# A change to a kernel

A Trainium2 kernel in raw Bass. Each change is traced through the code before it is run; then its result is given, and at the end why.

## The inputs

From the reference program:

~~~python
D_MODEL = 1024
BATCH = 1
SEQ = 512
DEPTH = 2
MEM_LEN = 256
EPS = 1e-6
N_EVEN = (DEPTH + 1) // 2
N_ODD = DEPTH // 2
HEAD_DIM = 64
SWA_Q_HEADS = (D_MODEL // 2) // HEAD_DIM
SWA_KV_HEADS = SWA_Q_HEADS // 4
WINDOW = 128
SWA_Q_COLS = SWA_Q_HEADS * HEAD_DIM
SWA_KV_COLS = SWA_KV_HEADS * HEAD_DIM
SWA_COLS = SWA_Q_COLS + 2 * SWA_KV_COLS
RWKV_HEADS = (D_MODEL // 2) // HEAD_DIM
RWKV_WIDTH = RWKV_HEADS * HEAD_DIM
RWKV_DECAY_RANK = 64
RWKV_A_RANK = 64
RWKV_GATE_RANK = 128
RWKV_COLS = 3 * RWKV_WIDTH + RWKV_DECAY_RANK + RWKV_A_RANK + RWKV_GATE_RANK
RWKV_LN_EPS = 64e-5
EVEN_IN_COLS = SWA_COLS + RWKV_COLS
EVEN_MIX_WIDTH = SWA_Q_COLS + RWKV_WIDTH
GLA_HEADS = 4
GLA_KEY_WIDTH = D_MODEL // 2
GLA_VAL_WIDTH = D_MODEL
GLA_DK = GLA_KEY_WIDTH // GLA_HEADS
GLA_DV = GLA_VAL_WIDTH // GLA_HEADS
GLA_GATE_RANK = 16
GLA_GATE_NORM = 16.0
GLA_CHUNK = 64
ODD_IN_COLS = 2 * GLA_KEY_WIDTH + 2 * GLA_VAL_WIDTH + GLA_GATE_RANK
XA_HEADS = 4
XA_HEAD_DIM = 128
~~~

The reference program's inputs, by name, type and shape:

~~~text
x: float32 [1, 512, 1024]
mem: float32 [1, 256, 1024]
norm_mix: float32 [2, 1024]
norm_xattn: float32 [2, 1024]
norm_moe: float32 [2, 1024]
norm_final: float32 [1024]
ev_w_in: float32 [1, 1024, 2560]
ev_sinks: float32 [1, 8]
ev_mu: float32 [1, 1792]
ev_w0: float32 [1, 512]
ev_w2: float32 [1, 64, 512]
ev_a0: float32 [1, 512]
ev_a2: float32 [1, 64, 512]
ev_g2: float32 [1, 128, 512]
ev_k_k: float32 [1, 512]
ev_k_a: float32 [1, 512]
ev_r_k: float32 [1, 8, 64]
ev_lnx_w: float32 [1, 512]
ev_lnx_b: float32 [1, 512]
ev_w_out: float32 [1, 1024, 1024]
od_w_in: float32 [1, 1024, 3088]
od_gate_up: float32 [1, 16, 512]
od_gate_b: float32 [1, 512]
od_onorm: float32 [1, 256]
od_w_out: float32 [1, 1024, 1024]
mem_norm: float32 [1024]
mem_wk: float32 [1024, 512]
mem_wv: float32 [1024, 512]
xa_wq: float32 [2, 1024, 512]
xa_wo: float32 [2, 512, 1024]
moe_w_group: float32 [2, 1024, 4]
moe_b_group: float32 [2, 4]
moe_w_expert: float32 [2, 1024, 32]
moe_b_expert: float32 [2, 32]
moe_w1: float32 [2, 32, 1024, 512]
moe_w3: float32 [2, 32, 1024, 512]
moe_w2: float32 [2, 32, 512, 1024]
~~~

## The kernel

This version passes the check below. Parts that the changes do not touch are left out, as marked.

~~~python
from contextlib import ExitStack
import concourse.bass as bass
from concourse import mybir
from concourse.alu_op_type import AluOpType as ALU
F32 = mybir.dt.float32
I32 = mybir.dt.int32
U32 = mybir.dt.uint32
ACT = mybir.ActivationFunctionType
AX = mybir.AxisListType
P = 128
SEQ, D, MEM = 512, 1024, 256
KD = D // P
TT = SEQ // P
MT = MEM // P
HD = 64
CH = 128
NCH = SEQ // CH
LEVELS = 7
EPS = 1e-6
GN_EPS = 64e-5
DECAY = 0.6065306597126334
GATE_NORM = 16.0
NEG = -1e30
NG, NE, NX = 4, 8, 32
NR = NG + NX
BLK = 64
NBLK = 52
NPAIR = NBLK // 2
MAX_TRIPS = 24
FF = 512
PARAMS = {}
NPAR = 0
for _name, _n in (("norm_mix", 16), ("norm_xattn", 16), ("norm_moe", 16), ("norm_final", 8), ("mem_norm", 8),
                  ("ev_mu", 14), ("ev_w0", 4), ("ev_a0", 4), ("ev_k_k", 4), ("ev_k_a", 4), ("ev_r_k", 4),
                  ("ev_lnx_w", 4), ("ev_lnx_b", 4), ("od_gate_b", 4), ("od_onorm", 2)):
    PARAMS[_name] = (NPAR, _n)
    NPAR += _n
LOADS = [("ev_q", 2), ("ev_kvx", 0), ("ev_r", 1), ("ev_k", 2), ("ev_v", 0), ("ev_o0", 1), ("ev_o1", 2),
# ... lines 39 to 42 left out
DMAS_OF = {"ev_q": 16, "ev_kvx": 2, "ev_o0": 3, "ev_o1": 3}
DONE = {"ev_q": ("proj_done", 4), "ev_kvx": ("proj_done", 8), "ev_r": ("proj_done", 12), "ev_k": ("proj_done", 16),
# ... lines 45 to 49 left out
PLAN_V = 5
def use_of(name):
    slot, loaded, former = dict(LOADS)[name], 0, None
    for n, sl in LOADS:
        if sl == slot:
            loaded += 16 * DMAS_OF.get(n, 1)
            if n == name:
                return slot, loaded, former
            former = DONE[n]
class Steps:
    def __init__(self, eng, sem):
        self.eng, self.sem, self.n, self.base = eng, sem, 0, 0
    def did(self, ins):
        ins.then_inc(self.sem, 1)
        self.n += 1
    def settle(self):
        self.eng.wait_ge(self.sem, self.base + self.n)
    def then(self, ins):
        self.did(ins)
        self.settle()
    def enter(self, i, per):
        self.outer, self.per = self.base + self.n, per
        self.base, self.n = i * per + self.outer, 0
    def leave(self, trips):
        assert self.n == self.per, (self.n, self.per)
        self.base, self.n = 0, self.outer + trips * self.per
def halves(ap, l):
    blocks = ap.rearrange("p (b h w) -> p b h w", h=2, w=1 << l)
    return blocks[:, :, 0, :], blocks[:, :, 1, :]
def trunk(nc, a, hrows, out):
    with ExitStack() as ctx:
        KB = 1024
        cursor = [16512]
        def sb(name, shape, dt=F32, at=None):
            size = 4
            for n in shape[1:]:
                size *= n
            if at is None:
                at = cursor[0]
                cursor[0] += -(-size // 32) * 32
            return nc.alloc_sbuf_tensor_at(name, shape, dt, offset=at, align_bytes=4)
        XT = sb("XT", [P, KD, SEQ])
        HT_AT = cursor[0]
        HT = sb("HT", [P, KD, SEQ])
        RING = cursor[0]
        W = [sb(f"W{i}", [P, 4096]) for i in range(6)]
        W8 = [w[:, :].rearrange("p (k n) -> p k n", k=8) for w in W]
        W4 = [w[:, :].rearrange("p (k n) -> p k n", k=4) for w in W]
        WORK = cursor[0]
# ... lines 99 to 112 left out
        def col(name, k):
            c = PARAMS[name][0] + k
            return par[:, c:c + 1]
# ... lines 116 to 124 left out
        SO = sb("SO", [P, 4, SEQ], at=WORK + 48 * KB)
# ... lines 126 to 133 left out
        sp = sb("sp", [P, 8, 2 * P], at=S3 + 16 * KB)
        spT = sb("spT", [P, 16 * P], at=S3 + 24 * KB)
        AR = sb("AR", [P, 4, 2, CH], at=S3)
        BT = sb("BT", [P, 4, CH], at=S3 + 4 * KB)
        KT = sb("KT", [P, 4, CH], at=S3 + 6 * KB)
        TOK = sb("TOK", [P, 4, 512], at=S3 + 8 * KB)
        MA = sb("MA", [P, 4, 2, 2, CH], at=S3 + 16 * KB)
        MK = sb("MK", [P, 4, 2, 2, CH], at=S3 + 24 * KB)
        XI = [sb(f"XI{r}", [P, 4, CH], at=S3 + (32 + 8 * r) * KB) for r in range(2)]
        XJ = [sb(f"XJ{r}", [P, 4, CH], at=S3 + (34 + 8 * r) * KB) for r in range(2)]
        TL = [sb(f"TL{r}", [P, 4, CH], at=S3 + (36 + 8 * r) * KB) for r in range(2)]
        UL = [sb(f"UL{r}", [P, 4, CH], at=S3 + (38 + 8 * r) * KB) for r in range(2)]
        AKV = sb("AKV", [P, 512], at=HT_AT)
        WT = sb("WT", [P, 4, CH], at=HT_AT + 2 * KB)
        Us = sb("Us", [P, 4, 2, HD], at=HT_AT + 4 * KB)
        CS = sb("CS", [P, 4, CH], at=HT_AT + 6 * KB)
# ... lines 150 to 153 left out
        VC = sb("VC", [P, 4, CH], at=WORK + 68 * KB)
# ... lines 155 to 159 left out
        smx = small[:, 3, :]
        snm = small[:, 4, :]
        ses = small[:, 5, :]
        sden = small[:, 6, :]
        srec = small[:, 7, :]
# ... lines 165 to 185 left out
        mkT = sb("mkT", [P, 4, MEM], at=WORK + 64 * KB)
# ... lines 187 to 190 left out
        xq = sb("xq", [P, 4, SEQ], at=WORK + 24 * KB)
        xo = sb("xo", [P, 4, SEQ], at=WORK + 32 * KB)
        xp = sb("xp", [P, 2, 4, MEM], at=WORK + 40 * KB)
# ... lines 194 to 217 left out
        nb = sb("nb", [P, NX], at=M1 + 2176)
# ... lines 219 to 226 left out
        nit = sb("nit", [P, 2], I32, at=M1 + 2752)
        nitf = sb("nitf", [P, 2], at=M1 + 2760)
        bei = sb("bei", [P, NBLK], I32, at=M1 + 2816)
# ... lines 230 to 248 left out
        act_ = [sb(f"act{b}", [P, 4, BLK], at=M3 + 18 * KB + KB * b) for b in range(2)]
        spread = sb("spread", [P, SEQ], at=M3 + 20 * KB)
        osb = sb("osb", [P, TT, D], at=WORK)
        ps = ctx.enter_context(nc.psum_tensor("ps", [P, 8, 512], F32))
        s = {n: ctx.enter_context(nc.semaphore(n)) for n in (
# ... lines 254 to 265 left out
        w_loaded = [ctx.enter_context(nc.semaphore(f"w_loaded{i}")) for i in range(3)]
        w13_in, w2_in = ([ctx.enter_context(nc.semaphore(f"{n}{b}")) for b in range(2)] for n in ("w13_in", "w2_in"))
        block = ctx.enter_context(nc.Block())
        @block.sync
        def _(sp):
# ... lines 271 to 293 left out
            def load(name):
                slot, _, former = use_of(name)
                if former:
                    sp.wait_ge(s[former[0]], former[1])
                for dst, src in sources[name]:
                    if len(dst.shape) == 3 and len(src.shape) == 2:
                        src = src.rearrange("(k p) n -> p k n", p=P)
                    sp.dma_start(dst, src).then_inc(w_loaded[slot], 16)
            def experts(L, pairs):
                before = pairs * 2
                sp.wait_ge(s["plan_v"], PLAN_V * (L + 1))
                trips = sp.value_load(nit[0:1, 0:1], min_val=1, max_val=MAX_TRIPS)
                sp.wait_ge(s["hh_done"], before + (L + 2))
                sp.sem_inc(s["go"], 1)
                with sp.Fori(0, trips) as i:
                    for b in range(2):
                        n = i * 2 + b
                        e = sp.value_load(bei[0:1, bass.ds(n, 1)], min_val=0, max_val=NX - 1)
                        w1, w3, w2 = (a[k][L][bass.ds(e, 1)][0].rearrange("(k p) n -> p k n", p=P) for k in ("moe_w1", "moe_w3", "moe_w2"))
                        sp.wait_ge(s["hh_done"], n + (before + L + 1))
                        sp.dma_start(W8[3 * b], w1).then_inc(w13_in[b], 16)
                        sp.dma_start(W8[3 * b + 1], w3).then_inc(w13_in[b], 16)
                        sp.wait_ge(s["y_done"], n + (before + L + 1))
                        sp.dma_start(W4[3 * b + 2], w2).then_inc(w2_in[b], 16)
                return trips
            for i, (name, _) in enumerate(LOADS[:LAYER0_LOADS]):
                load(name)
            pairs = experts(0, 0)
            sp.wait_ge(s["y_done"], pairs * 2 + 2)
            for name, _ in LOADS[LAYER0_LOADS:]:
                load(name)
            experts(1, pairs)
            dst = out[0].rearrange("(t p) d -> t p d", p=P)
            for t in range(TT):
                sp.wait_ge(s["f_taken"], t + 1)
                sp.dma_start(dst[t], osb[:, t, :]).then_inc(s["out_stored"], 16)
            sp.wait_ge(s["out_stored"], 16 * TT)
        @block.gpsimd
        def _(pool):
# ... lines 333 to 365 left out
            def even():
                with pool.Fori(0, NCH) as c:
                    pool.wait_ge(s["pre_v"], 2)
                    pool.wait_ge(s["ck_turned"], c * 4 + 1)
                    g.tensor_copy(VC[:, :, :], Vt[:, :, bass.ds(c * CH, CH)]).then_inc(s["ck_vc"], 1)
            def odd():
                with pool.Fori(0, NCH) as c:
                    pool.wait_ge(s["proj_taken"], DONE["od_v1"][1])
                    pool.wait_ge(s["ck_s"], c + NCH)
                    g.tensor_copy(gvc[:, :], gv[:, bass.ds(c, 1), :].rearrange("p a d -> p (a d)")).then_inc(s["ck_vc"], 1)
            def moe(L, pairs):
                pool.wait_ge(s["h_ready"], 8 * (4 + 3 * L))
                st.then(g.iota(io[:, :], pattern=[[1, SEQ]], base=0, channel_multiplier=0, allow_small_or_imprecise_dtypes=True))
                st.then(g.iota(io64[:, :], pattern=[[64, 8]], base=0, channel_multiplier=0, allow_small_or_imprecise_dtypes=True))
                g.iota(tokid[:, :], pattern=[[P, TT]], base=0, channel_multiplier=1,
                       allow_small_or_imprecise_dtypes=True).then_inc(s["plan_g"], 1)
                pool.wait_ge(s["plan_v"], PLAN_V * (L + 1))
                pool.wait_ge(s["h_stored"], 16 * TT * (L + 1))
                trips = pool.value_load(nit[0:1, 0:1], min_val=1, max_val=MAX_TRIPS)
                def gather(column):
                    st2.then(g.tensor_copy(idc[:, :], column))
                    pool.sem_inc(s["go"], 1)
                    g.indirect_dma_start(out=xg[:, :], out_offset=None, in_=hrows[:, :],
                                         in_offset=bass.IndirectOffsetOnAxis(ap=idc[:, :], axis=0)).then_inc(s["xg_in"], 16)
                st2 = Steps(pool, s["gb_step"])
                st2.base = pairs + L
                gather(idx[:, 0:1])
                with pool.Fori(0, trips) as i:
                    st2.enter(i, 1)
                    pool.wait_ge(s["xg_in"], (i + (pairs + L + 1)) * 16)
                    pool.wait_ge(s["xg_turned"], i + (pairs + L + 2))
                    gather(idx[:, bass.ds(i + 1, 1)])
                pool.wait_ge(s["xg_in"], (trips + 1 + pairs + L) * 16)
                pool.sem_inc(s["go"], 1)
                return trips
# ... lines 401 to 405 left out
        def _(act):
# ... lines 407 to 425 left out
            def norm(src, dst, width, early=False):
                for q in range(4):
                    if early:
                        act.wait_ge(s["xt_ready"], n["xt"] - 6 + 2 * q)
                    sc.activation(dst[:, 2 * q:2 * q + 2, :], src[:, 2 * q:2 * q + 2, :], ACT.Square).then_inc(s["sq_ready"], 1)
                n["norm"] += 1
                act.wait_ge(s["sum_ready"], n["norm"])
                if n["norm"] > 1:
                    act.wait_ge(s["h_ready"], 8 * (n["norm"] - 1))
                inverse_root(rs[:, 0:width], ps[:, 7, 0:width], D, 0).then_inc(s["rstd_ready"], 1)
            def inverse_root(dst, src, count, eps):
                st.then(sc.activation(dst, src, ACT.Ln, bias=cst[:, eps:eps + 1], scale=1.0 / count))
                return sc.activation(dst, dst, ACT.Exp, scale=-0.5)
            def take(dst, src=None, last=True, func=ACT.Copy, **k):
                act.wait_ge(s["proj_done"], n["proj"] + 1)
                if src is None:
                    src = ps[:, n["proj"] % 2, :]
                ins = sc.activation(dst, src, func, **k)
                if last:
                    ins.then_inc(s["proj_taken"], 1)
                    n["proj"] += 1
            def even():
# ... lines 448 to 453 left out
                def swa_exp(b):
                    act.wait_ge(s["sm_max"], b + 1)
                    for h in range(8):
                        sc.activation(sp[:, h, :], sp[:, h, :], ACT.Exp, bias=snm[:, h:h + 1], accum_out=sden[:, h:h + 1])
                    sc.activation(ses, ses, ACT.Exp).then_inc(s["sm_exp"], 1)
                def swa_pt(b):
                    act.wait_ge(s["sm_turned"], b + 1)
                    sc.activation(spT[:, :].rearrange("p (b n) -> p b n", b=4), ps[:, 4:8, :], ACT.Copy).then_inc(s["sm_pt"], 1)
                def swa_out(b):
                    act.wait_ge(s["sm_pv"], b + 1)
                    sc.activation(SO[:, :, b * P:b * P + P], ps[:, 2, :].rearrange("p (j q) -> p j q", j=4), ACT.Copy).then_inc(s["sm_out"], 1)
# ... lines 465 to 486 left out
                for j in range(4):
                    sc.activation(HT[:, j, :], Kt[:, j, :], ACT.Square, scale=col("ev_k_k", j)).then_inc(s["pre_a"], 1)
                act.wait_ge(s["pre_v"], 1)
                st.then(sc.activation(KKt[:, :, :], KKt[:, :, :], ACT.Ln))
                sc.activation(KKt[:, :, :], KKt[:, :, :], ACT.Exp, scale=-0.5).then_inc(s["pre_a"], 1)
                with act.Fori(0, NCH) as c:
                    act.wait_ge(s["ck_cs"], c + 1)
                    sc.activation(Ep[:, :, :], CS[:, :, :], ACT.Exp, scale=-DECAY)
                    sc.activation(Em[:, :, :], CS[:, :, :], ACT.Exp, scale=DECAY)
                    sc.activation(Epp[:, :, :], Dp[:, :, :], ACT.Exp, scale=-DECAY)
                    sc.activation(pc, mid, ACT.Exp, scale=-DECAY).then_inc(s["ck_exp"], 1)
                    for k in range(4):
                        act.wait_ge(s["ck_turned"], c * 4 + (k + 2))
# ... lines 500 to 521 left out
            def cross(L):
# ... lines 523 to 532 left out
                        take(mkT[:, j, :], ps[:, n["proj"] % 2, 0:MEM])
                    for t in range(MT):
                        take(mv[:, t, :])
                for h in range(4):
                    take(xq[:, h, :])
                off = 4 * (L + 1)
                for t in range(TT):
                    act.wait_ge(s["sm_max"], off + t + 1)
                    for h in range(4):
                        ins = sc.activation(xp[:, t % 2, h, :], ps[:, 4 + h // 2, MEM * (h % 2):MEM * (h % 2) + MEM], ACT.Exp,
                                            bias=snm[:, h:h + 1], scale=P ** -0.5, accum_out=sden[:, h:h + 1])
                    ins.then_inc(s["sm_exp"], 1)
                    act.wait_ge(s["sm_turned"], off + t + 1)
                    sc.activation(xpT[:, :, t * P:t * P + P], ps[:, 2:4, :].rearrange("p b (c q) -> p (b c) q", c=4), ACT.Copy).then_inc(s["sm_pt"], 1)
                for h in range(4):
                    act.wait_ge(s["sm_pv"], 4 + 4 * L + h + 1)
                    sc.activation(xo[:, h, :], ps[:, 4 + h, :], ACT.Copy).then_inc(s["sm_out"], 1)
                n["xt"] += 8
            def odd():
                norm(XT, HT, SEQ, early=True)
                act.dma_start(gup[:, :], a["od_gate_up"][0]).then_inc(s["gup_in"], 16)
                for t in (gq, gk):
                    for j in range(4):
                        take(t[:, j, :])
                for h in range(2):
                    for t in range(TT):
                        take(gv[:, t, 512 * h:512 * h + 512])
                take(gdT[:, :], ps[0:16, n["proj"] % 2, :])
                for j in range(4):
                    take(gl[:, j, :], func=ACT.Identity, bias=col("od_gate_b", j))
                act.wait_ge(s["proj_taken"], n["proj"])
                st.then(sc.activation(ge[:, :, :], gl[:, :, :], ACT.Abs))
                st.then(sc.activation(ge[:, :, :], ge[:, :, :], ACT.Exp, scale=-1.0))
                sc.activation(ge[:, :, :], ge[:, :, :], ACT.Ln, bias=1.0).then_inc(s["pre_a"], 1)
                for j in range(KD):
                    take(og[:, j, :], func=ACT.Silu)
                with act.Fori(0, NCH) as c:
                    act.wait_ge(s["ck_cs"], c + (NCH + 1))
                    sc.activation(gep[:, :, :], gcs[:, :, :], ACT.Exp, scale=1.0 / GATE_NORM)
                    sc.activation(gem[:, :, :], gcs[:, :, :], ACT.Exp, scale=-1.0 / GATE_NORM)
                    sc.activation(pc, mid, ACT.Exp, scale=1.0 / GATE_NORM).then_inc(s["ck_exp"], 1)
                    act.wait_ge(s["ck_turned"], c + (4 * NCH + 2))
                    sc.activation(gkt[:, :], ps[:, 0, :], ACT.Copy).then_inc(s["ck_tok"], 1)
                    act.wait_ge(s["ck_y"], c + (NCH + 1))
                    sc.activation(HT[:, :, bass.ds(c * CH, CH)], ps[:, 2:4, :].rearrange("p b (k t) -> p (b k) t", k=4),
                                  ACT.Copy).then_inc(s["ck_y_in"], 1)
                act.wait_ge(s["ck_y_in"], 2 * NCH + 1)
                act.wait_ge(s["ck_s"], 2 * NCH)
                sc.activation(gsq[:, :, :], HT[:, :, :], ACT.Square).then_inc(s["post_a"], 1)
                act.wait_ge(s["post_p"], 5)
                inverse_root(grs[:, :, :], ps[:, 4:8, :], 256, 0).then_inc(s["post_a"], 1)
                n["xt"] += 8
            def moe(L, pairs):
# ... lines 586 to 592 left out
                    act.dma_start(hrows[t * P:t * P + P, :], hk[:, t, :]).then_inc(s["h_stored"], 16)
                act.wait_ge(s["plan_v"], PLAN_V * L + 1)
                sc.activation(gex[:, :, :], gex[:, :, :], ACT.Exp).then_inc(s["plan_a"], 1)
                act.wait_ge(s["plan_v"], PLAN_V * L + 2)
                sc.activation(ee[:, :], dv[:, :], ACT.Exp).then_inc(s["plan_a"], 1)
                act.wait_ge(s["plan_v"], PLAN_V * (L + 1))
                trips = act.value_load(nit[0:1, 0:1], min_val=1, max_val=MAX_TRIPS)
                with act.Fori(0, trips) as i:
                    for b in range(2):
                        k = i * 2 + (pairs * 2 + b)
                        act.wait_ge(s["hh_done"], k + (L + 3))
                        sc.activation(hs[b][:, :], ps[:, 2 + b, :], ACT.Copy).then_inc(s["hs_in"], 1)
                        act.wait_ge(s["hs_turned"], k + 1)
                        sc.activation(sl[b][:, :, :], ps[:, 4, :].rearrange("p (f c) -> p f c", f=4)[:, :, 0:BLK], ACT.Silu).then_inc(s["sl_in"], 1)
                        act.wait_ge(s["y_done"], k + (L + 3))
                        for h in range(2):
                            ins = sc.activation(ysb[64 * b:64 * b + 64, 512 * h:512 * h + 512], ps[64 * h:64 * h + 64, 6, :], ACT.Copy)
# ... lines 610 to 623 left out
        def _(pe):
            te = nc.tensor
            n = {"proj": 0, "norm": 0, "h": 0, "xt": 8}
            def mm(o, l, r, first=True, last=True):
                return te.matmul(o, l, r, start=first, stop=last)
# ... lines 629 to 640 left out
            def norm(dst, width):
                pe.wait_ge(s["xt_ready"], n["xt"])
                if n["norm"]:
                    pe.wait_ge(s["rstd_ready"], n["norm"])
                for q in range(4):
                    pe.wait_ge(s["sq_ready"], 4 * n["norm"] + q + 1)
                    for k in (2 * q, 2 * q + 1):
                        ins = mm(ps[:, 7, 0:width], ones[:, :], dst[:, k, :], k == 0, k == KD - 1)
                ins.then_inc(s["sum_ready"], 1)
                n["norm"] += 1
            def project(o, pairs, free=None):
                if n["proj"] >= 2:
                    pe.wait_ge(s["proj_taken"], n["proj"] - 1)
                for k, (l, r) in enumerate(pairs):
                    ins = mm(o, l, r, k == 0, k == len(pairs) - 1)
                n["proj"] += 1
                ins.then_inc(s["proj_done"], 1)
            def bank():
                return ps[:, n["proj"] % 2, :]
            def weights(name):
                slot, loaded, _ = use_of(name)
                pe.wait_ge(w_loaded[slot], loaded)
                return slot
            def residual(tiles_of, count):
                for mt in range(KD):
                    if mt >= 2:
                        pe.wait_ge(s["xt_ready"], n["xt"] + mt - 1)
                    pairs = tiles_of(mt)
                    for k, (l, r) in enumerate(pairs):
                        ins = mm(ps[:, 2 + mt % 2, :], l, r, k == 0, k == len(pairs) - 1)
                    ins.then_inc(s["res_done"], 1)
                n["xt"] += 8
# ... lines 673 to 687 left out
                def scores(b):
                    pe.wait_ge(s["proj_taken"], 5 if b == 0 else 6)
                    if b:
                        pe.wait_ge(s["sm_pt"], b)
                    for j in range(4):
                        for g in range(2):
                            r = slice(64 * g, 64 * g + 64)
                            ins = mm(ps[:, 4 + 2 * g + j // 2, 256 * (j % 2):256 * (j % 2) + 256],
                                     sqT[r, j, b * P:b * P + P], skT[r, b * P:b * P + 2 * P])
                    ins.then_inc(s["sm_scored"], 1)
                def turn(b):
                    pe.wait_ge(s["sm_norm"], b + 1)
                    for i in range(16):
                        ins = te.transpose(ps[:, 4 + i // 4, P * (i % 4):P * (i % 4) + P], sp[:, i // 2, P * (i % 2):P * (i % 2) + P], ident[:, :])
                    ins.then_inc(s["sm_turned"], 1)
                def pv(b):
                    pe.wait_ge(s["sm_pt"], b + 1)
                    if b:
                        pe.wait_ge(s["sm_out"], b)
                    for j in range(4):
                        for g in range(2):
                            for half in range(2):
                                i = 2 * (4 * g + j) + half
                                ins = mm(ps[64 * g:64 * g + 64, 2, j * P:j * P + P], sv[:, b + half, 64 * g:64 * g + 64],
                                         spT[:, P * i:P * i + P], half == 0, half == 1)
                    ins.then_inc(s["sm_pv"], 1)
# ... lines 714 to 837 left out
            def cross(L):
# ... lines 839 to 855 left out
                pe.wait_ge(s["h_ready"], 8 * n["norm"])
                slot = weights(f"xq{L}")
                for h in range(4):
                    project(bank(), [(W8[slot][:, k, P * h:P * h + P], HT[:, k, :]) for k in range(KD)])
                off = 4 * (L + 1)
                pe.wait_ge(s["proj_taken"], n["proj"])
                for t in range(TT):
                    if t:
                        pe.wait_ge(s["sm_exp"], off + t)
                    for h in range(4):
                        ins = mm(ps[:, 4 + h // 2, MEM * (h % 2):MEM * (h % 2) + MEM], xq[:, h, t * P:t * P + P], mkT[:, h, :])
                    ins.then_inc(s["sm_scored"], 1)
                    pe.wait_ge(s["sm_norm"], off + t + 1)
                    if t:
                        pe.wait_ge(s["sm_pt"], off + t)
                    for i in range(8):
                        ins = te.transpose(ps[:, 2 + i // 4, P * (i % 4):P * (i % 4) + P], xp[:, t % 2, i // 2, P * (i % 2):P * (i % 2) + P], ident[:, :])
                    ins.then_inc(s["sm_turned"], 1)
                pe.wait_ge(s["sm_pt"], off + TT)
                for h in range(4):
                    for t in range(MT):
                        ins = mm(ps[:, 4 + h, :], mv[:, t, P * h:P * h + P], xpT[:, 2 * h + t, :], t == 0, t == 1)
                    ins.then_inc(s["sm_pv"], 1)
                slot = weights(f"xo{L}")
                pe.wait_ge(s["sm_out"], off + TT)
                residual(lambda mt: [(W4[slot][:, k, P * mt:P * mt + P], xo[:, k, :]) for k in range(4)], 4)
            def odd():
                norm(HT, SEQ)
                pe.wait_ge(s["h_ready"], 8 * n["norm"])
                for name in ("od_q", "od_k"):
                    slot = weights(name)
                    for j in range(4):
                        project(bank(), [(W8[slot][:, k, P * j:P * j + P], HT[:, k, :]) for k in range(KD)])
                for name in ("od_v0", "od_v1"):
                    slot = weights(name)
                    for t in range(TT):
                        project(bank(), [(HT[:, k, t * P:t * P + P], W8[slot][:, k, :]) for k in range(KD)])
                slot = weights("od_gd")
                project(ps[0:16, n["proj"] % 2, :], [(W8[slot][:, k, 0:16], HT[:, k, :]) for k in range(KD)])
                pe.wait_ge(s["gup_in"], 16)
                pe.wait_ge(s["proj_taken"], n["proj"])
                for j in range(4):
                    project(bank(), [(gup[:, P * j:P * j + P], gdT[:, :])])
                for name in ("od_og0", "od_og1"):
                    slot = weights(name)
                    for j in range(4):
                        project(bank(), [(W8[slot][:, k, P * j:P * j + P], HT[:, k, :]) for k in range(KD)])
                pe.wait_ge(s["proj_taken"], n["proj"])
                with pe.Fori(0, NCH) as c:
                    pe.wait_ge(s["ck_el"], c + (NCH + 1))
                    pe.wait_ge(s["ck_vc"], c + (NCH + 1))
                    pe.wait_ge(s["ck_y_in"], c + (NCH + 1))
                    for h in range(4):
                        ins = te.transpose(ps[:, 0, h * P:h * P + P], gkc[:, h, :], ident[:, :])
                    ins.then_inc(s["ck_turned"], 1)
                    for h in range(4):
                        ins = mm(ps[:, 1, h * P:h * P + P], gkc[:, h, :], gqc[:, h, :])
                    ins.then_inc(s["ck_mat"], 1)
                    pe.wait_ge(s["ck_masked"], c + (8 * NCH + 1))
                    for e in range(KD):
                        o = ps[:, 2 + e // 4, P * (e % 4):P * (e % 4) + P]
                        mm(o, gvc[:, e * P:e * P + P], gat[:, e // 2, :], True, False)
                        ins = mm(o, gsn[:, e // 2, P * (e % 2):P * (e % 2) + P], gqc[:, e // 2, :], False, True)
                    ins.then_inc(s["ck_y"], 1)
                    pe.wait_ge(s["ck_tok"], c + (4 * NCH + 1))
                    for h in range(4):
                        ins = mm(ps[:, 4 + h // 2, 256 * (h % 2):256 * (h % 2) + 256], gkt[:, h * P:h * P + P], gvc[:, 256 * h:256 * h + 256])
                    ins.then_inc(s["ck_s"], 1)
                pe.wait_ge(s["post_a"], 3)
                pe.wait_ge(s["gst_read"], 1)
                for h in range(4):
                    for t in range(2):
                        ins = mm(ps[:, 4 + h, :], ones[:, :], gsq[:, 2 * h + t, :], t == 0, t == 1)
                ins.then_inc(s["post_p"], 1)
                pe.wait_ge(s["post_v"], 5)
                slots = [weights("od_o0"), weights("od_o1")]
                residual(lambda mt: [(W8[slots[mt // 4]][:, k, P * (mt % 4):P * (mt % 4) + P], HT[:, k, :]) for k in range(KD)], KD)
            def moe(L, pairs):
# ... lines 934 to 958 left out
                                     table[:, i, :].rearrange("p (n b) -> p b n", b=2)[:, b, :], i == 0, i == 7)
                ins.then_inc(s["plan_p"], 1)
                pe.wait_ge(s["plan_p"], 3 * (L + 1))
                pe.sem_inc(s["hh_done"], 1)
                pe.sem_inc(s["y_done"], 1)
                pe.wait_ge(s["plan_v"], PLAN_V * (L + 1))
                trips = pe.value_load(nit[0:1, 0:1], min_val=1, max_val=MAX_TRIPS)
                def turn_rows(arrived):
                    pe.wait_ge(s["xg_in"], arrived)
                    for k in range(KD):
                        ins = te.transpose(ps[:, k // 4, P * (k % 4):P * (k % 4) + P], xg[:, k * P:k * P + P], ident[:, :])
                    ins.then_inc(s["xg_turned"], 1)
                def add_pair(free):
                    for k in range(KD):
                        free(k)
                        ins = mm(ps[:, (5, 7)[k % 2], :], ysb[:, k * P:k * P + P], spread[:, :])
                        ins.then_inc(s["added"], 1)
                turn_rows(pairs * 16 + 16 * (L + 1))
                with pe.Fori(0, trips) as i:
                    for b in range(2):
                        k0 = i * 2 + (pairs * 2 + b)
                        if b == 0:
                            pe.wait_ge(s["xgT_in"], i + (pairs + (L + 1)))
                        pe.wait_ge(w13_in[b], (i + 1) * 32 + pairs * 32)
                        for k in range(KD):
                            x = xgT[:, k, BLK * b:BLK * b + BLK]
                            mm(ps[0:64, 2 + b, :], x, W8[3 * b][:, k, :], k == 0, k == KD - 1)
                            ins = mm(ps[64:128, 2 + b, :], x, W8[3 * b + 1][:, k, :], k == 0, k == KD - 1)
                        ins.then_inc(s["hh_done"], 1)
                        if b == 0:
                            pe.wait_ge(s["y_in"], k0 + 1)
                            pe.wait_ge(s["spread_in"], i + (pairs + (L + 1)))
                            add_pair(lambda k: pe.wait_ge(s["add_in"], i * 8 + (pairs * 8 + (k + 1))))
                        else:
# ... lines 993 to 996 left out
                        ins.then_inc(s["hs_turned"], 1)
                        pe.wait_ge(s["act_in"], k0 + 1)
                        pe.wait_ge(w2_in[b], (i + 1) * 16 + pairs * 16)
                        pe.wait_ge(s["y_in"], k0 + 1)
                        for f in range(4):
                            for h in range(2):
                                ins = mm(ps[64 * h:64 * h + 64, 6, :], act_[b][:, f, :], W4[3 * b + 2][:, f, 512 * h:512 * h + 512],
                                         f == 0, f == 3)
                        ins.then_inc(s["y_done"], 1)
                pe.wait_ge(s["y_in"], (trips + pairs) * 2 + 1)
                pe.wait_ge(s["spread_in"], trips + (pairs + (L + 1)))
                pe.wait_ge(s["add_in"], (trips + pairs) * 8 + 2)
                pe.sem_inc(s["go"], 1)
                def taken(k):
                    if k >= 2:
                        pe.wait_ge(s["xt_ready"], n["xt"] + k - 1)
# ... lines 1013 to 1030 left out
        def _(dve):
            st = Steps(dve, s["v_step"])
            ve = nc.vector
            n = {"norm": 0, "xt": 8}
            def bcast(ap, shape):
                return ap.broadcast_to(shape)
            dve.sem_inc(s["add_in"], 2)
# ... lines 1038 to 1045 left out
            def norm(src, dst, width, gain, first):
                n["norm"] += 1
                dve.wait_ge(s["rstd_ready"], n["norm"])
                for k in range(KD):
                    ve.scalar_tensor_tensor(dst[:, k, :], src[:, k, :], col(gain, first + k), rs[:, 0:width], ALU.mult, ALU.mult).then_inc(s["h_ready"], 1)
            def residual():
                for mt in range(KD):
                    dve.wait_ge(s["res_done"], n["res"] + mt + 1)
                    ve.tensor_tensor(XT[:, mt, :], ps[:, 2 + mt % 2, :], XT[:, mt, :], ALU.add).then_inc(s["xt_ready"], 1)
                n["res"] += 8
            n["res"] = 0
            def even():
# ... lines 1058 to 1067 left out
                    ve.tensor_tensor(ses, bc[:, 0:8], smx, ALU.subtract).then_inc(s["sm_max"], 1)
# ... lines 1069 to 1071 left out
                    ve.tensor_tensor(sp[:, :, :], sp[:, :, :], bcast(srec.unsqueeze(2), [P, 8, 2 * P]), ALU.mult).then_inc(s["sm_norm"], 1)
# ... lines 1073 to 1092 left out
                with dve.Fori(0, NCH) as c:
# ... lines 1094 to 1117 left out
                    def masked(r, l):
                        return ve.tensor_tensor(TL[r][:, :, :] if l else XJ[r][:, :, :], MA[:, :, r, 0, :],
                                                bcast(level[:, l, :].unsqueeze(1), [P, 4, CH]), ALU.mult)
                    for r in range(2):
                        st.then(masked(r, 0))
                        ve.tensor_tensor(XJ[r][:, :, :], XJ[r][:, :, :], bcast(ident[:, :].unsqueeze(1), [P, 4, CH]), ALU.add).then_inc(s["iv_tl"], 1)
                    for r in range(2):
                        masked(r, 1).then_inc(s["iv_tl"], 1)
# ... lines 1126 to 1164 left out
                residual()
            def cross(L):
                norm(XT, HT, SEQ, "norm_xattn", 8 * L)
                if L == 0:
                    norm(memT, memN, MEM, "mem_norm", 0)
                off = 4 * (L + 1)
                for t in range(TT):
                    dve.wait_ge(s["sm_scored"], off + t + 1)
                    st.then(ve.tensor_reduce(smx[:, 0:4], ps[:, 4:6, :].rearrange("p b (h k) -> p (b h) k", h=2), AX.X, ALU.max))
                    ve.tensor_scalar(snm[:, 0:4], smx[:, 0:4], -(P ** -0.5), None, ALU.mult).then_inc(s["sm_max"], 1)
                    dve.wait_ge(s["sm_exp"], off + t + 1)
                    st.then(ve.reciprocal(srec[:, 0:4], sden[:, 0:4]))
                    ve.tensor_tensor(xp[:, t % 2, :, :], xp[:, t % 2, :, :], bcast(srec[:, 0:4].unsqueeze(2), [P, 4, MEM]), ALU.mult).then_inc(s["sm_norm"], 1)
                residual()
            def odd():
                norm(XT, HT, SEQ, "norm_mix", 8)
                dve.wait_ge(s["proj_taken"], 59)
                st.then(ve.tensor_scalar(gz[:, :, :], gl[:, :, :], 0.0, None, ALU.min))
                dve.wait_ge(s["pre_a"], 8)
                st.then(ve.tensor_tensor(gl[:, :, :], gz[:, :, :], ge[:, :, :], ALU.subtract))
                st.then(ve.memset(gst[:, :, :], 0.0))
                with dve.Fori(0, NCH) as c:
                    st.enter(c, 5)
                    t = bass.ds(c * CH, CH)
                    for j in range(4):
                        ins = ve.tensor_tensor_scan(gcs[:, j, :], ones[:, :], gl[:, j, t], 0.0, ALU.mult, ALU.add)
                    st.then(ins)
                    st.then(ve.tensor_copy(mid.unsqueeze(2), gcs[:, :, CH // 2 - 1:CH // 2]))
                    ve.tensor_tensor(gcs[:, :, :], gcs[:, :, :], bcast(mid.unsqueeze(2), [P, 4, CH]), ALU.subtract).then_inc(s["ck_cs"], 1)
                    dve.wait_ge(s["ck_exp"], c + (NCH + 1))
                    ve.scalar_tensor_tensor(gqc[:, :, :], gq[:, :, t], P ** -0.5, gep[:, :, :], ALU.mult, ALU.mult)
                    ve.tensor_tensor(gsn[:, :, :], gst[:, :, :], bcast(pc.unsqueeze(2), [P, 4, 256]), ALU.mult)
                    st.then(ve.tensor_copy(fc.unsqueeze(2), gep[:, :, CH - 1:CH]))
                    ve.tensor_tensor(gkc[:, :, :], gk[:, :, t], gem[:, :, :], ALU.mult).then_inc(s["ck_el"], 1)
                    dve.wait_ge(s["ck_mat"], c + (8 * NCH + 1))
                    ve.tensor_tensor(gat[:, :, :], ps[:, 1, :].rearrange("p (h t) -> p h t", h=4),
                                     bcast(tri[:, 1, :].unsqueeze(1), [P, 4, CH]), ALU.mult).then_inc(s["ck_masked"], 1)
                    dve.wait_ge(s["ck_s"], c + (NCH + 1))
                    st.then(ve.tensor_tensor(gsn[:, :, :], ps[:, 4:6, :].rearrange("p b (h v) -> p (b h) v", h=2), gsn[:, :, :], ALU.add))
                    st.then(ve.tensor_tensor(gst[:, :, :], gsn[:, :, :], bcast(fc.unsqueeze(2), [P, 4, 256]), ALU.mult))
                    st.leave(NCH)
                dve.sem_inc(s["gst_read"], 1)
                dve.wait_ge(s["post_a"], 4)
                for k in range(KD):
                    ins = ve.scalar_tensor_tensor(HT[:, k, :], HT[:, k, :], col("od_onorm", k % 2), grs[:, k // 2, :], ALU.mult, ALU.mult)
                st.then(ins)
                ve.tensor_tensor(HT[:, :, :], HT[:, :, :], og[:, :, :], ALU.mult).then_inc(s["post_v"], 1)
                residual()
            def moe(L, pairs):
# ... lines 1214 to 1227 left out
                st.then(ins)
                ve.tensor_tensor(gex[:, :, :], lg[:, :, 0:NG], bcast(g8[:, :, 0:1], [P, TT, NG]), ALU.subtract).then_inc(s["plan_v"], 1)
                st.then(ve.tensor_copy(gidx[:, :].unsqueeze(2), gi8[:, :, 0:1]))
                st.then(ve.tensor_tensor(ogh[:, :, :], bcast(io[:, 0:NG].unsqueeze(1), [P, TT, NG]),
# ... lines 1232 to 1255 left out
                dve.wait_ge(s["plan_p"], 3 * L + 2)
                ve.tensor_copy(rk[:, :, :], ps[:, 5, 0:P].rearrange("p (t e) -> p t e", t=TT))
                st.then(ve.tensor_copy(cn[:, :], ps[:, 5, P:P + NX]))
                c8 = cmp[:, 0:NX * 8].rearrange("p (e k) -> p e k", k=8)
                st.then(ve.tensor_tensor(c8, bcast(cn[:, :].unsqueeze(2), [P, NX, 8]), bcast(io64[:, :].unsqueeze(1), [P, NX, 8]), ALU.is_gt))
                st.then(ve.tensor_reduce(nb[:, :], c8, AX.X, ALU.add))
                st.then(ve.tensor_tensor_scan(pend[:, :], ones[:, 0:NX], nb[:, :], 0.0, ALU.mult, ALU.add))
                st.then(ve.tensor_tensor(pst[:, :], pend[:, :], nb[:, :], ALU.subtract))
                oh8 = oh[:, :, :, :].rearrange("p t c e -> p (t c) e")
                pe8 = cmp[:, 0:8 * NX].rearrange("p (i e) -> p i e", i=8)
                for ci in range(2):
                    ins = ve.tensor_tensor(cmp[:, 0:8 * NX].rearrange("p (t c e) -> p t c e", t=TT, c=2)[:, :, ci, :], oh[:, :, ci, :], rk[:, :, :], ALU.mult)
                st.then(ins)
# ... lines 1269 to 1292 left out
                st.then(ve.tensor_copy(slot_gate[:, :], ps[:, 6, 32:32 + NPAIR]))
                st.then(ve.tensor_copy(idx[:, :], ps[:, 6, 0:NPAIR]))
                ve.tensor_copy(slot_tok[:, :], idx[:, :]).then_inc(s["plan_v"], 1)
                ve.memset(ysb[:, :], 0.0)
                ve.memset(spread[:, :], 0.0).then_inc(s["spread_in"], 1)
                dve.wait_ge(s["plan_v"], PLAN_V * (L + 1))
                trips = dve.value_load(nit[0:1, 0:1], min_val=1, max_val=MAX_TRIPS)
                dve.wait_ge(s["spread_in"], pairs + (L + 1))
                def take_rows(turned):
                    dve.wait_ge(s["xg_turned"], turned)
                    ve.tensor_copy(xgT[:, :, :], ps[:, 0:2, :].rearrange("p b (k c) -> p (b k) c", k=4)).then_inc(s["xgT_in"], 1)
                take_rows(pairs + (L + 2))
                with dve.Fori(0, trips) as i:
# ... lines 1306 to 1310 left out
                    for b in range(2):
# ... lines 1312 to 1314 left out
                        ve.tensor_tensor(act_[b][:, :, :], ps[:, 4, :].rearrange("p (f c) -> p f c", f=4)[:, :, BLK:2 * BLK],
                                         sl[b][:, :, :], ALU.mult).then_inc(s["act_in"], 1)
                dve.wait_ge(s["add_in"], (trips + pairs) * 8 + 2)
                for k in range(KD):
                    dve.wait_ge(s["added"], (trips + pairs) * 8 + (8 * L + k + 1))
                    ve.tensor_tensor(XT[:, k, :], ps[:, (5, 7)[k % 2], :], XT[:, k, :], ALU.add).then_inc(s["xt_ready"], 1)
                return trips
# ... lines 1322 to 1328 left out
_INS = ["x", "mem", "norm_mix", "norm_xattn", "norm_moe", "norm_final", "ev_w_in", "ev_sinks", "ev_mu", "ev_w0", "ev_w2",
# ... lines 1330 to 1332 left out
def kernel(**inputs):
# ... lines 1334 to 1339 left out
    for name in _INS:
        arr = _np.ascontiguousarray(inputs[name])
        arrays[f"in_{name}"] = arr
        args[name] = nc.dram_tensor(f"in_{name}", arr.shape, _mybir.dt.from_np(arr.dtype), kind="ExternalInput").ap()
    hrows = nc.dram_tensor("hrows", (SEQ, D), F32, kind="Internal").ap()
    out = nc.dram_tensor("out_0", (1, SEQ, D), F32, kind="ExternalOutput").ap()
# ... lines 1346 to 1349 left out
~~~

## The check

Each version is built for the chip and then run in the instruction-level simulator with its race detector on. The run must end, and the outputs must be finite and agree with the reference within bounds. A version can fail by a data race, a semaphore race, a deadlock, NaN or inf, wrong values, a read of memory that it has not written, or a refusal by the build. The simulator fills memory that was never written with NaN and refuses most reads of bytes that still belong to an earlier tile.

## Change 1, to the kernel above

~~~diff
--- before.py
+++ after.py
@@ -26,7 +26,8 @@
 BLK = 64
 NBLK = 52
 NPAIR = NBLK // 2
-MAX_TRIPS = 24
+MIN_TRIPS, MAX_TRIPS = SEQ * 2 // BLK // 2, 24
+EXPERT = (3, 0)
 FF = 512
 PARAMS = {}
 NPAR = 0
@@ -299,29 +300,39 @@
                     if len(dst.shape) == 3 and len(src.shape) == 2:
                         src = src.rearrange("(k p) n -> p k n", p=P)
                     sp.dma_start(dst, src).then_inc(w_loaded[slot], 16)
+            def load_expert(L, b, e, i, pairs):
+                w1, w3, w2 = (a[k][L][e][0].rearrange("(k p) n -> p k n", p=P) for k in ("moe_w1", "moe_w3", "moe_w2"))
+                if i is not None:
+                    sp.wait_ge(s["hh_done"], i * 2 + (pairs * 2 + (b + L)))
+                sp.dma_start(W8[EXPERT[b]], w1).then_inc(w13_in[b], 16)
+                sp.dma_start(W8[EXPERT[b] + 1], w3).then_inc(w13_in[b], 16)
+                if i is not None:
+                    sp.wait_ge(s["y_done"], i * 2 + (pairs * 2 + (b + L)))
+                sp.dma_start(W4[EXPERT[b] + 2], w2).then_inc(w2_in[b], 16)
             def experts(L, pairs):
-                before = pairs * 2
                 sp.wait_ge(s["plan_v"], PLAN_V * (L + 1))
-                trips = sp.value_load(nit[0:1, 0:1], min_val=1, max_val=MAX_TRIPS)
-                sp.wait_ge(s["hh_done"], before + (L + 2))
-                sp.sem_inc(s["go"], 1)
-                with sp.Fori(0, trips) as i:
-                    for b in range(2):
-                        n = i * 2 + b
-                        e = sp.value_load(bei[0:1, bass.ds(n, 1)], min_val=0, max_val=NX - 1)
-                        w1, w3, w2 = (a[k][L][bass.ds(e, 1)][0].rearrange("(k p) n -> p k n", p=P) for k in ("moe_w1", "moe_w3", "moe_w2"))
-                        sp.wait_ge(s["hh_done"], n + (before + L + 1))
-                        sp.dma_start(W8[3 * b], w1).then_inc(w13_in[b], 16)
-                        sp.dma_start(W8[3 * b + 1], w3).then_inc(w13_in[b], 16)
-                        sp.wait_ge(s["y_done"], n + (before + L + 1))
-                        sp.dma_start(W4[3 * b + 2], w2).then_inc(w2_in[b], 16)
+                trips = sp.value_load(nit[0:1, 0:1], min_val=MIN_TRIPS, max_val=MAX_TRIPS)
+                def block(b, i):
+                    e = sp.value_load(bei[0:1, bass.ds(i * 2 + b, 1)], min_val=0, max_val=NX - 1)
+                    load_expert(L, b, bass.ds(e, 1), None if isinstance(i, int) else i, pairs)
+                block(1, 0)
+                with sp.Fori(1, trips) as i:
+                    block(0, i)
+                    block(1, i)
                 return trips
+            def first_expert(L, pairs):
+                sp.wait_ge(s["res_done"], 8 + 16 * L)
+                load_expert(L, 0, slice(0, 1), None, pairs)
             for i, (name, _) in enumerate(LOADS[:LAYER0_LOADS]):
                 load(name)
+                if name == "xk":
+                    first_expert(0, 0)
             pairs = experts(0, 0)
             sp.wait_ge(s["y_done"], pairs * 2 + 2)
             for name, _ in LOADS[LAYER0_LOADS:]:
                 load(name)
+                if name == "xo1":
+                    first_expert(1, pairs)
             experts(1, pairs)
             dst = out[0].rearrange("(t p) d -> t p d", p=P)
             for t in range(TT):
@@ -381,7 +392,7 @@
                        allow_small_or_imprecise_dtypes=True).then_inc(s["plan_g"], 1)
                 pool.wait_ge(s["plan_v"], PLAN_V * (L + 1))
                 pool.wait_ge(s["h_stored"], 16 * TT * (L + 1))
-                trips = pool.value_load(nit[0:1, 0:1], min_val=1, max_val=MAX_TRIPS)
+                trips = pool.value_load(nit[0:1, 0:1], min_val=MIN_TRIPS, max_val=MAX_TRIPS)
                 def gather(column):
                     st2.then(g.tensor_copy(idc[:, :], column))
                     pool.sem_inc(s["go"], 1)
@@ -536,12 +547,17 @@
                 for h in range(4):
                     take(xq[:, h, :])
                 off = 4 * (L + 1)
-                for t in range(TT):
+                def exps(t):
                     act.wait_ge(s["sm_max"], off + t + 1)
                     for h in range(4):
-                        ins = sc.activation(xp[:, t % 2, h, :], ps[:, 4 + h // 2, MEM * (h % 2):MEM * (h % 2) + MEM], ACT.Exp,
-                                            bias=snm[:, h:h + 1], scale=P ** -0.5, accum_out=sden[:, h:h + 1])
+                        q = 4 * (t % 2) + h
+                        ins = sc.activation(xp[:, t % 2, h, :], ps[:, 4 + 2 * (t % 2) + h // 2, MEM * (h % 2):MEM * (h % 2) + MEM], ACT.Exp,
+                                            bias=snm[:, q:q + 1], scale=P ** -0.5, accum_out=sden[:, q:q + 1])
                     ins.then_inc(s["sm_exp"], 1)
+                exps(0)
+                for t in range(TT):
+                    if t + 1 < TT:
+                        exps(t + 1)
                     act.wait_ge(s["sm_turned"], off + t + 1)
                     sc.activation(xpT[:, :, t * P:t * P + P], ps[:, 2:4, :].rearrange("p b (c q) -> p (b c) q", c=4), ACT.Copy).then_inc(s["sm_pt"], 1)
                 for h in range(4):
@@ -596,7 +612,7 @@
                 act.wait_ge(s["plan_v"], PLAN_V * L + 2)
                 sc.activation(ee[:, :], dv[:, :], ACT.Exp).then_inc(s["plan_a"], 1)
                 act.wait_ge(s["plan_v"], PLAN_V * (L + 1))
-                trips = act.value_load(nit[0:1, 0:1], min_val=1, max_val=MAX_TRIPS)
+                trips = act.value_load(nit[0:1, 0:1], min_val=MIN_TRIPS, max_val=MAX_TRIPS)
                 with act.Fori(0, trips) as i:
                     for b in range(2):
                         k = i * 2 + (pairs * 2 + b)
@@ -859,12 +875,16 @@
                     project(bank(), [(W8[slot][:, k, P * h:P * h + P], HT[:, k, :]) for k in range(KD)])
                 off = 4 * (L + 1)
                 pe.wait_ge(s["proj_taken"], n["proj"])
+                def scores(t):
+                    if t >= 2:
+                        pe.wait_ge(s["sm_exp"], off + t - 1)
+                    for h in range(4):
+                        ins = mm(ps[:, 4 + 2 * (t % 2) + h // 2, MEM * (h % 2):MEM * (h % 2) + MEM], xq[:, h, t * P:t * P + P], mkT[:, h, :])
+                    ins.then_inc(s["sm_scored"], 1)
+                scores(0)
                 for t in range(TT):
-                    if t:
-                        pe.wait_ge(s["sm_exp"], off + t)
-                    for h in range(4):
-                        ins = mm(ps[:, 4 + h // 2, MEM * (h % 2):MEM * (h % 2) + MEM], xq[:, h, t * P:t * P + P], mkT[:, h, :])
-                    ins.then_inc(s["sm_scored"], 1)
+                    if t + 1 < TT:
+                        scores(t + 1)
                     pe.wait_ge(s["sm_norm"], off + t + 1)
                     if t:
                         pe.wait_ge(s["sm_pt"], off + t)
@@ -962,7 +982,7 @@
                 pe.sem_inc(s["hh_done"], 1)
                 pe.sem_inc(s["y_done"], 1)
                 pe.wait_ge(s["plan_v"], PLAN_V * (L + 1))
-                trips = pe.value_load(nit[0:1, 0:1], min_val=1, max_val=MAX_TRIPS)
+                trips = pe.value_load(nit[0:1, 0:1], min_val=MIN_TRIPS, max_val=MAX_TRIPS)
                 def turn_rows(arrived):
                     pe.wait_ge(s["xg_in"], arrived)
                     for k in range(KD):
@@ -982,8 +1002,8 @@
                         pe.wait_ge(w13_in[b], (i + 1) * 32 + pairs * 32)
                         for k in range(KD):
                             x = xgT[:, k, BLK * b:BLK * b + BLK]
-                            mm(ps[0:64, 2 + b, :], x, W8[3 * b][:, k, :], k == 0, k == KD - 1)
-                            ins = mm(ps[64:128, 2 + b, :], x, W8[3 * b + 1][:, k, :], k == 0, k == KD - 1)
+                            mm(ps[0:64, 2 + b, :], x, W8[EXPERT[b]][:, k, :], k == 0, k == KD - 1)
+                            ins = mm(ps[64:128, 2 + b, :], x, W8[EXPERT[b] + 1][:, k, :], k == 0, k == KD - 1)
                         ins.then_inc(s["hh_done"], 1)
                         if b == 0:
                             pe.wait_ge(s["y_in"], k0 + 1)
@@ -1000,7 +1020,7 @@
                         pe.wait_ge(s["y_in"], k0 + 1)
                         for f in range(4):
                             for h in range(2):
-                                ins = mm(ps[64 * h:64 * h + 64, 6, :], act_[b][:, f, :], W4[3 * b + 2][:, f, 512 * h:512 * h + 512],
+                                ins = mm(ps[64 * h:64 * h + 64, 6, :], act_[b][:, f, :], W4[EXPERT[b] + 2][:, f, 512 * h:512 * h + 512],
                                          f == 0, f == 3)
                         ins.then_inc(s["y_done"], 1)
                 pe.wait_ge(s["y_in"], (trips + pairs) * 2 + 1)
@@ -1168,13 +1188,19 @@
                 if L == 0:
                     norm(memT, memN, MEM, "mem_norm", 0)
                 off = 4 * (L + 1)
+                def find_max(t):
+                    q, p = slice(4 * (t % 2), 4 * (t % 2) + 4), 4 + 2 * (t % 2)
+                    dve.wait_ge(s["sm_scored"], off + t + 1)
+                    st.then(ve.tensor_reduce(smx[:, q], ps[:, p:p + 2, :].rearrange("p b (h k) -> p (b h) k", h=2), AX.X, ALU.max))
+                    ve.tensor_scalar(snm[:, q], smx[:, q], -(P ** -0.5), None, ALU.mult).then_inc(s["sm_max"], 1)
+                find_max(0)
                 for t in range(TT):
-                    dve.wait_ge(s["sm_scored"], off + t + 1)
-                    st.then(ve.tensor_reduce(smx[:, 0:4], ps[:, 4:6, :].rearrange("p b (h k) -> p (b h) k", h=2), AX.X, ALU.max))
-                    ve.tensor_scalar(snm[:, 0:4], smx[:, 0:4], -(P ** -0.5), None, ALU.mult).then_inc(s["sm_max"], 1)
+                    if t + 1 < TT:
+                        find_max(t + 1)
+                    q = slice(4 * (t % 2), 4 * (t % 2) + 4)
                     dve.wait_ge(s["sm_exp"], off + t + 1)
-                    st.then(ve.reciprocal(srec[:, 0:4], sden[:, 0:4]))
-                    ve.tensor_tensor(xp[:, t % 2, :, :], xp[:, t % 2, :, :], bcast(srec[:, 0:4].unsqueeze(2), [P, 4, MEM]), ALU.mult).then_inc(s["sm_norm"], 1)
+                    st.then(ve.reciprocal(srec[:, q], sden[:, q]))
+                    ve.tensor_tensor(xp[:, t % 2, :, :], xp[:, t % 2, :, :], bcast(srec[:, q].unsqueeze(2), [P, 4, MEM]), ALU.mult).then_inc(s["sm_norm"], 1)
                 residual()
             def odd():
                 norm(XT, HT, SEQ, "norm_mix", 8)
@@ -1259,6 +1285,7 @@
                 c8 = cmp[:, 0:NX * 8].rearrange("p (e k) -> p e k", k=8)
                 st.then(ve.tensor_tensor(c8, bcast(cn[:, :].unsqueeze(2), [P, NX, 8]), bcast(io64[:, :].unsqueeze(1), [P, NX, 8]), ALU.is_gt))
                 st.then(ve.tensor_reduce(nb[:, :], c8, AX.X, ALU.add))
+                st.then(ve.tensor_scalar(nb[:, 0:1], nb[:, 0:1], 1.0, None, ALU.max))
                 st.then(ve.tensor_tensor_scan(pend[:, :], ones[:, 0:NX], nb[:, :], 0.0, ALU.mult, ALU.add))
                 st.then(ve.tensor_tensor(pst[:, :], pend[:, :], nb[:, :], ALU.subtract))
                 oh8 = oh[:, :, :, :].rearrange("p t c e -> p (t c) e")
@@ -1296,7 +1323,7 @@
                 ve.memset(ysb[:, :], 0.0)
                 ve.memset(spread[:, :], 0.0).then_inc(s["spread_in"], 1)
                 dve.wait_ge(s["plan_v"], PLAN_V * (L + 1))
-                trips = dve.value_load(nit[0:1, 0:1], min_val=1, max_val=MAX_TRIPS)
+                trips = dve.value_load(nit[0:1, 0:1], min_val=MIN_TRIPS, max_val=MAX_TRIPS)
                 dve.wait_ge(s["spread_in"], pairs + (L + 1))
                 def take_rows(turned):
                     dve.wait_ge(s["xg_turned"], turned)
~~~

### Trace

1. Hunks in order.
- Constants: MIN_TRIPS = 512*2//64//2 = 8; EXPERT = (3, 0), so b=0 uses W3, W4, W5 and b=1 uses W0, W1, W2.
- Sync: `load_expert`, `experts` and `first_expert` replace the old loop; the `hh_done` wait of `before + (L + 2)` and the `go` increment go away; block (0,0) is preloaded, block (1,0) is unguarded, the loop runs from 1.
- Pool, ACT, PE, DVE: `min_val=MIN_TRIPS`.
- ACT, PE, DVE in `cross`: scores go to banks 4-5 or 6-7 by t%2; smx, snm, sden, srec use columns 4*(t%2)..+4; everything runs one t ahead.
- PE in `moe`: ring slots by EXPERT.
- DVE plan: `nb[:, 0:1]` becomes at least 1.

2. Cross, PE against ACT. `scores(t)` for t>=2 waits `sm_exp` >= off+t-1. At t=2 that is off+1, the end of `exps(0)`, the last reader of banks 4-5. At t=3 it is off+2, the end of `exps(1)` on banks 6-7. `find_max` of the same t precedes its exps through `sm_max`. Is bank 7 still in use by the norm when `scores(1)` writes it? PE waits `h_ready` >= 8*n["norm"] before the xq projections, and `h_ready` follows `rstd_ready`, which follows the read of bank 7. Closed.

3. Cross, small columns and xp. `exps(2)` overwrites xp[0] and sden[0:4]. In loop t=0, ACT waited `sm_turned` >= off+1, so the transposes of xp[0] are done. `exps(2)` also waits `sm_max` off+3, which DVE raises after the settled reciprocal of t=0. `find_max(2)` overwrites snm[0:4] after DVE waited `sm_exp` off+1. `srec` at t=2 is rewritten after `sm_exp` off+3, whose chain passes `sm_turned` off+1 and hence `sm_norm` off+1. Eight columns exist: `swa_exp` indexes `snm[:, h:h + 1]` for h up to 7.

4. Cross, progress. PE does scores 0 and 1, then waits `sm_norm` off+1. DVE does maxima 0 and 1, waits `sm_exp` off+1 and normalizes. ACT does exps 0 and 1, then waits `sm_turned`. No cycle. At t=3 nothing runs ahead; `pv` into banks 4-7 waits `sm_pt` off+4, after all exps on ACT. This part is ordered.

5. Plan. Does block 0 always belong to expert 0? With nb[0] >= 1, pend[0] >= 1, so the first block belongs to expert 0, as the preload `slice(0, 1)` assumes. The in-place max sits between two `st.then`, so it settles on both sides. Total blocks: at least 1024/64 = 16, giving 8 trips or more. Maximum: 1024 assignments over 32 experts give at most 47 blocks; with an empty expert 0, 46+1 = 47. That is 24 trips. The lines that form bei and nit are left out.

6. Preload. `first_expert(0, 0)` waits `res_done` >= 8, the last matmul of the first residual; L=1 waits 24, which is after even, cross 0 and odd. The printed ev_o0 and ev_o1 loads stand early in LOADS; the place of xk is left out. Whether W3-W5 carry other buffers at that time depends on the left-out definition of S3, so nothing is rested on it.

7. Base of `hh_done`. How large is it before the first block of layer L? The passing sync code waited `before + (L + 2)` = 2 at L=0 before loading any expert, and PE's first block waits for that load, so the base is at least 2. ACT reads the first block's bank after `k + (L + 3)` = 3, so block 0 itself must supply the 3. The base is therefore 2+L, with 2*pairs added at L=1. Of this PE's `pe.sem_inc(s["hh_done"], 1)` gives one per layer; the remaining one is in left-out lines. `y_done` has the same base: sync's wait for the end of layer 0 is `pairs * 2 + 2`.

8. What must the reuse wait be? Block n overwrites the weights of block n-2. After block n-2 the count is base + (n-1) = n + L + 1 + before. The old line was `n + (before + L + 1)`, exactly that. The new line is `i * 2 + (pairs * 2 + (b + L))` = n + before + L, one less. Does starting at i=1 restore the one? No: n = i*2+b is still the absolute block number.

9. First trip, L=0, i=1, b=0. n=2: the wait is `hh_done` >= 2, which the base meets before block 0 has run. Sync then issues `sp.dma_start(W8[EXPERT[b]], w1)` into W3 and the next into W4. PE's block 0 reads `W8[EXPERT[b]]` = W3 and W4, and only its end makes the count 3. The `y_done` wait is also >= 2, so w2 goes into W5 before block 0's second matmul group reads it.

10. Does another wait hold sync back? Within `experts` it waits only `plan_v` >= 5 and the two counts; the value loads of nit and bei wait for nothing further. Plan completion says nothing of block 0, which needs the gathered rows after the plan. The old wait is removed, but it too would have been met at 2.

11. Second writer of W3. Sync never waits on `w13_in[0]`; formerly the order passed through PE's wait and `hh_done`. Now, at layer 1, the preload's write to W3 and the trip-1 write to W3 are two DMAs from one engine with no semaphore between them. The Trainium skill, "DMA: Bandwidth & Descriptors", states that two DMAs through the same engine are not ordered and that the completion semaphore is the ordering a kernel author has.

12. Later trips. i=1, b=1: the wait is 3, met at the end of block 0, while W0 and W1 belong to block 1, whose end makes 4. Middle trip i=4, b=0: the wait is 8, block 5's end; W3 holds block 6, whose end makes 9. Last trip at 8 trips, i=7, b=1: the wait is 15, but block 13 ends at 16. Layer 1 shifts both sides by 1 + 2*pairs, so the deficit remains.

13. Semaphore side effect. With early loads, PE's wait on `w13_in[0]` is at layer 1 no longer separated from the increments of the trip-1 loads, so mixed increments could meet it there. The preload's increments normally arrive during cross, so this comes second to the overlapping accesses on W3. Overwritten weights would also give wrong values, later still.

14. Block (1,0) without a wait writes W0-W2 after `plan_v`, which follows the cross residual read of its ring weights. Left-out router lines decide any remainder.

15. Weighing: cross and the plan change close. The reuse wait one short is certain on every schedule, since at L=0, trip 1 it is met by the starting count. The forecast is unordered accesses to W3 first, a data race, ahead of the possible semaphore race and wrong values.

Verdict before the run: it fails with a data race (chance of passing: 4 in 100).

### Result

The version failed with a data race.

~~~text
RaceCondition: Single-core race (core 0)
READ(W3_54) without proper synchronization with prior op WRITE(W3_54) that updates w13_in0 to 48, but this READ only waited on w13_in0 >= 32. The prior op is SDMA packets on HWDGE queue of SP (qSPDynamicHW) engines 0,1,2,3,4,5,6,7,8,9,10,11,12,13,14,15 (#37 on engine 0).
Prior Instruction I-293 :  SP DMACopy out=[dt.float32@W3_54_set:[[4096, 128], [512, 8], [1, 512]], R64[SP_bcreg0_lo:SP_bcreg0_hi]] in=[dt.float32@in_moe_w1_set:R[SP_tmp_291][[512, 128], [65536, 8], [1, 512]], R64[SP_bcreg0_lo:SP_bcreg0_hi]] queue=qSPDynamicHW mode=Copy oob_is_err=True cce_op=AluOpType.bypass single_packet=False ant_dge_precooked=True  update:S[w13_in0]+=16
Current Instruction I-2805 :  PE Matmult wait:S[w13_in0]>=R[PE_tmp_2802] out=[dt.float32@ps_set+1024:[[4096, 64], [1, 512]]] in=[dt.float32@W3_54_set:[[4096, 128], [1, 512]], dt.float32@xgT_186_set:[[1024, 128], [1, 64]]] start_tensor_calc=True stop_tensor_calc=False tile_size=(128, 64) tile_position=(0, 0) 
~~~

## Trying a fix

Steps 8 and 9 found this fault: the W3 write raising w13_in0 to 48 is the trip-1 load, released one count early against the PE matmul waiting for 32. Both reuse waits, `hh_done` and `y_done`, need the missing one, since each guards its own ring tiles.

~~~diff
--- before.py
+++ after.py
@@ -304,9 +304,9 @@
                 w1, w3, w2 = (a[k][L][e][0].rearrange("(k p) n -> p k n", p=P) for k in ("moe_w1", "moe_w3", "moe_w2"))
                 if i is not None:
-                    sp.wait_ge(s["hh_done"], i * 2 + (pairs * 2 + (b + L)))
+                    sp.wait_ge(s["hh_done"], i * 2 + (pairs * 2 + (b + L + 1)))
                 sp.dma_start(W8[EXPERT[b]], w1).then_inc(w13_in[b], 16)
                 sp.dma_start(W8[EXPERT[b] + 1], w3).then_inc(w13_in[b], 16)
                 if i is not None:
-                    sp.wait_ge(s["y_done"], i * 2 + (pairs * 2 + (b + L)))
+                    sp.wait_ge(s["y_done"], i * 2 + (pairs * 2 + (b + L + 1)))
                 sp.dma_start(W4[EXPERT[b] + 2], w2).then_inc(w2_in[b], 16)
             def experts(L, pairs):
~~~

At layer 0, trip 1, `b` = 0, both waits now ask for 3, which only block 0 supplies, after PE's waits on w13_in0 and w2_in0. The later increments are therefore ordered after those waits. PE needs from sync before these counts only loads that sync has already issued, so no cycle arises. The remaining risk is the layer 1 preload into W3 to W5, whose earlier users are likely in left-out lines, and the unguarded block 1. That risk is smaller than the evidence for the cure. Chance of passing: 84 in 100.

The patched version passed the check.

The run confirms that both waits, one count higher, order the reloads behind the blocks that still read the ring; the patched version was not run on a chip. The patch cures the fault. It keeps the preload and the one-ahead `cross`, and gives up only an overlap that was unsafe. The `y_done` half was not tested alone. The forecast's remark on earlier users of W3 to W5 rested on left-out lines, as it says.

## Why change 1 failed

The deciding rule comes from the code's counts: a reuse wait on a count that the slot's readers raise has to ask for at least the count that the last reader of the slot supplies. Before the change `n + (before + L + 1)` did so. A chip would likely be harmed (not run): the Trainium skill, "Trainium Architecture — The Big Picture", says engines synchronise only through semaphores, so block 0 may multiply by another expert's weights.

The trace in hindsight. The forecast before the change's run was right, and steps 8 and 9 decided it. The base in step 7 was inferred from printed waits because one increment lies in left-out lines; the runs bear it out. Steps 6 and 14 left the ring's earlier contents open for lack of lines; the run of the patched version raised no objection there.

The second faults of steps 11 and 13, at layer 1, went with the same cure. There the count in `hh_done` that block 0 supplies implies that PE has already passed its wait on `w13_in[0]`, so the trip-1 increments come after that wait, and the preload's writes have landed before the second write is issued.

To carry over. When a reuse wait is rewritten, recount it from the semaphore's starting value, beginning with the first trip that reloads a slot: at no trip may it be met before the last read of what the slot still holds has ended. Peeling off the first trip does not change that count while the block number stays absolute.
